# A change to a kernel

A Trainium2 kernel in raw Bass. Each change is traced through the code before it is run; then its result is given, and at the end why.

## The inputs

From the reference program:

~~~python
D_MODEL = 1024
BATCH = 1
SEQ = 512
DEPTH = 2
DEC_BATCH = 8
DEC_SEQ = 8
PAST_LEN = 256
PAGE_SIZE = 128
N_HEADS = 4
HEAD_K = 128
HEAD_V = 128
MIX_W = N_HEADS * HEAD_V
N_BRANCH = 4
CHUNK = 64
CONV_W = 4
GDN_CONV_CH = 3 * MIX_W
DIFF_DK = 64
Q_BLOCK = 128
N_KEYS = 128
N_EXPERTS = N_KEYS * N_KEYS
PEER_HEADS = 8
PEER_DK = 128
PEER_TOPK = 16
PEER_BLOCK = 256
EPS = 1e-6
SPLIT_SIZES = (MIX_W, MIX_W, MIX_W, MIX_W,
               MIX_W, MIX_W, MIX_W, MIX_W,
               GDN_CONV_CH, MIX_W, N_HEADS, N_HEADS,
               N_HEADS * 2 * DIFF_DK, N_HEADS * 2 * DIFF_DK, MIX_W,
               N_BRANCH * D_MODEL)
N_IN = sum(SPLIT_SIZES)
kernel_name = 'hybrid_retention_hgrn2_gdn_diffattn_peer_step'
~~~

The reference program's inputs, by name, type and shape:

~~~text
x_prompt: float32 [1, 512, 1024]
x_sample: float32 [8, 8, 1024]
state_ret: float32 [2, 8, 4, 128, 128]
state_hgrn: float32 [2, 8, 4, 128, 128]
state_gdn: float32 [2, 8, 4, 128, 128]
state_gdn_conv: float32 [2, 8, 3, 1536]
cache_k: float32 [2, 20, 128, 4, 2, 64]
cache_v: float32 [2, 20, 128, 4, 128]
page_table: int32 [8, 2]
norm_mix: float32 [2, 1024]
w_in: float32 [2, 1024, 11784]
ret_norm: float32 [2, 512]
hgrn_lb_logits: float32 [2, 512]
hgrn_norm: float32 [2, 512]
gdn_conv: float32 [2, 4, 1536]
gdn_a_log: float32 [2, 4]
gdn_dt_bias: float32 [2, 4]
gdn_norm: float32 [2, 512]
diff_q_norm: float32 [2, 64]
diff_k_norm: float32 [2, 64]
diff_lambda: float32 [2, 4, 64]
diff_norm: float32 [2, 512]
w_branch: float32 [2, 4, 512, 1024]
w_out: float32 [2, 1024, 1024]
norm_ffn: float32 [2, 1024]
peer_wq: float32 [2, 1024, 2048]
peer_keys: float32 [2, 8, 2, 128, 128]
peer_u: float32 [2, 16384, 1024]
peer_v: float32 [2, 16384, 1024]
~~~

## The kernel

This version passes the check below. Parts that the changes do not touch are left out, as marked.

~~~python
from contextlib import ExitStack, contextmanager
import numpy as np
import concourse.bass as bass
from concourse import mybir
F32 = mybir.dt.float32
F32R = mybir.dt.float32r
F16 = mybir.dt.float16
U32 = mybir.dt.uint32
I32 = mybir.dt.int32
ALU = mybir.AluOpType
ACT = mybir.ActivationFunctionType
AX_X = mybir.AxisListType.X
P = 128
# ... lines 14 to 16 left out
SEQ = 512
DEC_B, DEC_T = 8, 8
NS = DEC_B * DEC_T
N = SEQ + NS
TILES = 5
NP_ = TILES * P
HALF = N // 2
# ... lines 24 to 30 left out
DK = 64
EPS = 1e-6
K_SCALE = float(P) ** -0.5
S_SCALE = float(DK) ** -0.5
PH_HEADS = 8
TOPK = 16
NKEY = 128
FAR = 1e30
BANK = 512
G_SCALE = 4096.0
# ... lines 41 to 66 left out
L_NM, L_NF = 0, KD
# ... lines 68 to 87 left out
    def link(instruction):
        count[0] += 1
        instruction.then_inc(sem, 1)
        engine.wait_ge(sem, count[0])
    return link
def bank(T, b, width=BANK):
    return T.ps[:, b * BANK:b * BANK + width]
# ... lines 95 to 110 left out
def pe_ahead(nc, pe, T, s, slots, u, b, banks=1):
# ... lines 112 to 118 left out
        last = nc.tensor.matmul(bank(T, b)[:, 0:HALF], T.wr[:, slot, k, :], T.xn[:, k, a * HALF:(a + 1) * HALF],
                                start=(k == 0), stop=(k == KD - 1))
    last.then_inc(s["ahead"], 1)
def load_tile(sp, T, s, l, h, column, slot, after=0):
# ... lines 123 to 125 left out
def act_take(nc, act, T, s, u, b, dst, func=ACT.Copy, scale=1.0, dst_minus=None):
    cols = slice(u % 2 * HALF, (u % 2 + 1) * HALF)
# ... lines 128 to 130 left out
    nc.scalar.activation(dst[:, cols], bank(T, b)[:, 0:HALF], func, scale=scale).then_inc(s["taken"], 1)
def pe_value_tile(nc, T, t, b):
    for k in range(KD):
        last = nc.tensor.matmul(bank(T, b)[:, 0:2 * P], tile(T.xn[:, k, :], t), T.wtm[:, k, :],
                                start=(k == 0), stop=(k == KD - 1))
# ... lines 136 to 139 left out
def norm_stage(nc, T, l, first):
# ... lines 141 to 143 left out
    with stage(nc, *names) as (block, s):
# ... lines 145 to 154 left out
        def _(act):
# ... lines 156 to 159 left out
            act.wait_ge(s["summed"], 1)
            nc.scalar.activation(T.rs, halves(T, 0), ACT.Ln, bias=T.eps, scale=1.0 / D).then_inc(s["scaled"], 1)
            act.wait_ge(s["scaled"], 1)
            nc.scalar.activation(T.rs, T.rs, ACT.Exp, scale=-0.5).then_inc(s["rooted"], 1)
            if not first:
                for k in range(KD):
                    act.wait_ge(s["normed"], k + 1)
                    nc.scalar.copy(T.xh[:, k, :], T.xn[:, k, 0:N]).then_inc(s["high"], 1)
            if first:
# ... lines 169 to 174 left out
                nc.scalar.activation(T.ga2, T.ga2, ACT.Exp, scale=-1.0).then_inc(s["sp_exp"], 1)
# ... lines 176 to 182 left out
        def _(pe):
# ... lines 184 to 186 left out
            wide_product(nc, T, 0, lambda k: T.ones, lambda k: T.sq[:, k, :], KD).then_inc(s["summed"], 1)
# ... lines 188 to 198 left out
        def _(dve):
# ... lines 200 to 204 left out
            g0 = L_NM if first else L_NF
# ... lines 206 to 216 left out
            if first:
                lp = T.pl[:, L_LAM:L_LAM + 4 * DK].rearrange("p (a b d) -> p a b d", a=2, b=2)
                link(nc.vector.tensor_tensor(T.lprod, lp[:, :, 0, :], lp[:, :, 1, :], ALU.mult))
                nc.vector.tensor_reduce(T.lam[:, 0:2], T.lprod, AX_X, ALU.add).then_inc(s["lam_ready"], 1)
# ... lines 221 to 228 left out
                nc.vector.tensor_tensor(T.ga, ab[:, :, 0:H],
                                        T.pl[:, L_DT:L_DT + H].unsqueeze(1).to_broadcast([P, TILES, H]),
                                        ALU.add).then_inc(s["a_ready"], 1)
                dve.wait_ge(s["sp_exp"], 1)
                nc.vector.tensor_scalar(T.ga2, T.ga2, 1.0, None, ALU.add).then_inc(s["sp_in"], 1)
# ... lines 234 to 240 left out
def first_head_stage(nc, T, l):
    with stage(nc, *W_SEMS, *AHEAD, "hc_in", "values_in", "valued", "copied") as (block, s):
# ... lines 243 to 263 left out
        def _(act):
            for u in range(6):
                act_take(nc, act, T, s, u, u % 2, T.ret[u // 2], ACT.Silu if u >= 4 else ACT.Copy)
            for t in range(TILES):
                act.wait_ge(s["valued"], t + 1)
                nc.scalar.copy(T.vt[:, t, 0:2 * P], bank(T, 2 + t)[:, 0:2 * P]).then_inc(s["copied"], 1)
# ... lines 270 to 272 left out
        last = nc.tensor.matmul(T.ps[:, t * P:(t + 1) * P], T.kt[:, t, :], values(t), start=True, stop=True)
# ... lines 274 to 278 left out
        last = nc.tensor.matmul(bank(T, 2 + a), T.kt[0:NS, 4, :],
                                T.vx[0:NS, 4 * a:4 * a + 4, :], start=True, stop=True)
    last.then_inc(s["u_sample"], 1)
def pe_outputs(nc, pe, T, s, values, q_prompt, q_sample):
    for t in range(4):
        o = T.ps[:, 4 * BANK + t * P:4 * BANK + (t + 1) * P]
        nc.tensor.matmul(o, values(t), tile(T.sc, t), start=True, stop=(t == 0))
        if t:
            nc.tensor.matmul(o, T.st[:, t, :], tile(q_prompt, t), start=False, stop=True)
    nc.tensor.matmul(bank(T, 5, P), values(4), tile(T.sc, 4), start=True, stop=False)
    for b in range(DEC_B):
        last = nc.tensor.matmul(bank(T, 5)[:, b * DEC_T:(b + 1) * DEC_T], T.s_in[:, b, :],
                                q_sample[:, SEQ + b * DEC_T:SEQ + (b + 1) * DEC_T],
                                start=False, stop=(b == DEC_B - 1))
    last.then_inc(s["o_ready"], 1)
def dve_spread_values(nc, T, s, values):
    nc.vector.tensor_tensor(T.vx[0:NS], values.unsqueeze(1).to_broadcast([NS, DEC_B, P]),
                            T.general[0:NS, C_BS:C_BS + DEC_B].unsqueeze(2).to_broadcast([NS, DEC_B, P]),
                            ALU.mult).then_inc(s["vx_ready"], 1)
def dve_prompt_states(nc, dve, T, s, link, decay):
    dve.wait_ge(s["u_prompt"], 1)
    link(nc.vector.tensor_copy(T.st[:, 1, :], T.ps[:, 0:P]))
    for t in range(1, 4):
        op = nc.vector.scalar_tensor_tensor(out=T.st[:, t + 1, :], in0=T.st[:, t, :], scalar=decay[:, t:t + 1],
                                            in1=T.ps[:, t * P:(t + 1) * P], op0=ALU.mult, op1=ALU.add)
# ... lines 304 to 306 left out
def dve_sample_states(nc, dve, T, s, link, decay):
    dve.wait_ge(s["s_loaded"], 16)
    link(nc.vector.tensor_tensor(T.s_new[:], T.s_in[:], decay.unsqueeze(2).to_broadcast([P, DEC_B, P]), ALU.mult))
    dve.wait_ge(s["u_sample"], 1)
    nc.vector.tensor_tensor(T.s_new[:], T.s_new[:],
                            T.ps[:, 2 * BANK:4 * BANK].rearrange("p (s v) -> p s v", s=DEC_B),
                            ALU.add).then_inc(s["s_ready"], 1)
# ... lines 314 to 322 left out
def act_root(nc, act, T, s):
    act.wait_ge(s["o_summed"], 1)
    nc.scalar.activation(T.rs, halves(T, 6), ACT.Ln, bias=T.eps, scale=1.0 / P).then_inc(s["o_mean"], 1)
    act.wait_ge(s["o_mean"], 1)
    nc.scalar.activation(T.rs, T.rs, ACT.Exp, scale=-0.5).then_inc(s["o_root"], 1)
# ... lines 328 to 333 left out
    link(nc.vector.scalar_tensor_tensor(out=two(out), in0=two(bank(T, 4, N)), scalar=gain, in1=T.rs,
                                        op0=ALU.mult, op1=ALU.mult))
# ... lines 336 to 341 left out
def retention_stage(nc, T, l, h, slot):
# ... lines 343 to 345 left out
    with stage(nc, *W_SEMS, *AHEAD, "small_in", "scored", "turned", "sc_ready", *FINISH, *STATES) as (block, s):
# ... lines 347 to 375 left out
        def _(act):
            def take(u):
                b = 1 if u < 3 else 1 - u % 2
                if u < 2:
                    act_take(nc, act, T, s, u, b, hq, scale=K_SCALE)
# ... lines 381 to 392 left out
        def _(dve):
# ... lines 394 to 396 left out
            nc.vector.tensor_tensor(T.kt[:], bank(T, 6, NP_).rearrange("p (t k) -> p t k", t=TILES),
                                    T.hc[:, H_KD:H_KD + TILES].unsqueeze(2).to_broadcast([P, TILES, P]),
# ... lines 399 to 407 left out
def act_take_gdn(nc, act, T, s, u, b):
# ... lines 409 to 414 left out
    if a == 0:
        nc.scalar.copy(xp[:, 3:3 + HALF], bank(T, b)[:, 0:HALF]).then_inc(s["taken"], 1)
    else:
        nc.scalar.copy(xp[:, 3 + HALF:3 + SEQ], bank(T, b)[:, 0:SEQ - HALF])
        nc.scalar.copy(history(xp)[:, :, 3:3 + DEC_T],
                       bank(T, b)[:, SEQ - HALF:HALF].rearrange("p (s t) -> p s t", s=DEC_B)).then_inc(s["taken"], 1)
def hgrn_stage(nc, T, l, h, slot):
# ... lines 422 to 427 left out
    with stage(nc, *W_SEMS, *AHEAD, "lb_in", "lb_exp", "level_v", "level_a", "scored", "masked_",
# ... lines 429 to 442 left out
        def _(pe):
# ... lines 444 to 447 left out
            for t in range(TILES):
# ... lines 449 to 452 left out
                for i in range(n):
                    lhs, rhs = (ke[0], q) if i == 0 else (ke[i - 1], qf[i - 1])
                    last = nc.tensor.matmul(T.ps[:, b * BANK + i * P:b * BANK + (i + 1) * P],
# ... lines 456 to 472 left out
        def _(act):
# ... lines 474 to 476 left out
            for r in range(LEVELS):
# ... lines 478 to 480 left out
                nc.scalar.copy(blocks(qf[r + 1], r)[:, :, 0, :], blocks(qf[r], r)[:, :, 0, :])
                nc.scalar.copy(blocks(ke[r + 1], r)[:, :, 1, :], blocks(ke[r], r)[:, :, 1, :]).then_inc(s["level_a"], 1)
# ... lines 483 to 491 left out
        def _(dve):
# ... lines 493 to 498 left out
            link(nc.vector.tensor_reduce(lb[:, 2:3], lb[:, 0:2], AX_X, ALU.add))
            link(nc.vector.reciprocal(lb[:, 2:3], lb[:, 2:3]))
            link(nc.vector.tensor_scalar(lb[:, 0:2], lb[:, 0:2], lb[:, 2:3], None, ALU.mult))
            link(nc.vector.tensor_tensor(lb[:, 1:2], lb[:, 0:1], lb[:, 1:2], ALU.add))
            link(nc.vector.tensor_tensor(lb[:, 1:2], lb[:, 1:2], lb[:, 0:1], ALU.subtract))
            link(nc.vector.tensor_tensor(lb[:, 1:2], lb[:, 1:2], T.pl[:, L_LB:L_LB + 1], ALU.mult))
            link(nc.vector.tensor_scalar(lb[:, 3:4], lb[:, 1:2], -1.0, 1.0, ALU.mult, ALU.add))
            link(nc.vector.tensor_scalar(fd, f, lb[:, 3:4], lb[:, 1:2], ALU.mult, ALU.add))
# ... lines 507 to 510 left out
            for r in range(LEVELS):
# ... lines 512 to 517 left out
                wide = lambda c: pair[:, :, c].unsqueeze(2).to_broadcast([P, nb, 1 << r])
# ... lines 519 to 524 left out
                dve.sem_inc(s["level_v"], 1)
# ... lines 526 to 529 left out
            for t in range(TILES):
# ... lines 531 to 533 left out
                nc.vector.tensor_tensor(masked[:, 0:n * P], T.ps[:, b * BANK:b * BANK + n * P],
                                        T.general[:, C_MSK:C_MSK + n * P], ALU.mult).then_inc(s["masked_"], 1)
                dve.wait_ge(s["masked_"], t + 1)
                link(nc.vector.tensor_reduce(tile(T.sc, t), masked[:, 0:n * P].rearrange("p (m i) -> p i m", m=n),
                                             AX_X, ALU.add))
                dve.sem_inc(s["sc_ready"], 1)
# ... lines 540 to 545 left out
def gdn_stage(nc, T, l, h, slot, more):
# ... lines 547 to 557 left out
    col, ecol, tcol, kcol, becol = (T.cols[:, i * TILES:(i + 1) * TILES] for i in range(5))
    d8 = T.cols[:, 5 * TILES:5 * TILES + DEC_B]
# ... lines 560 to 565 left out
    with stage(nc, *W_SEMS, *AHEAD, *names, *FINISH, *STATES) as (block, s):
# ... lines 567 to 590 left out
        def _(pe):
# ... lines 592 to 599 left out
            one = lambda c: bank(T, 6)[:, c:c + 1]
            for t in range(TILES):
                nc.tensor.matmul(one(t), ut(t), T.lgh[:, t, :], start=True, stop=True)
                total = T.ones if t < 4 else T.general[:, C_BLK:C_BLK + P]
                nc.tensor.matmul(one(TILES + t), total, T.lgh[:, t, :], start=True, stop=True)
# ... lines 605 to 691 left out
        def _(act):
            def take(u):
                if u < 4:
                    act_take(nc, act, T, s, u, 3 if u == 1 else 7, T.att[u // 2])
                else:
                    act_take(nc, act, T, s, u, 7 if u < 10 else u - 10, T.ret[u // 2 - 3],
                             ACT.Silu if u >= 10 else ACT.Copy)
            take(0)
            take(1)
            for c, dst in enumerate((q, k, v)):
                act.wait_ge(s["conv_done"], c + 1)
                nc.scalar.activation(dst[:, 0:N], dst[:, 0:N], ACT.Silu).then_inc(s["silu_done"], 1)
# ... lines 704 to 706 left out
            for c, src in enumerate((q, k)):
                nc.scalar.activation(sq[c][:, 0:N], src[:, 0:N], ACT.Square).then_inc(s["sq_done"], 1)
# ... lines 709 to 711 left out
            for c in range(2):
                act.wait_ge(s["ss_ln"], c + 1)
                nc.scalar.activation(sq[c][:, 0:N], sq[c][:, 0:N], ACT.Exp, scale=-0.5).then_inc(s["ss_root"], 1)
            act.wait_ge(s["ahead"], 5)
            nc.scalar.copy(T.vt[:, 0:4, 2 * P:3 * P], bank(T, 7).rearrange("p (t v) -> p t v", t=4)
# ... lines 717 to 727 left out
            nc.scalar.copy(rt, bank(T, 4, NP_)).then_inc(s["rt_ready"], 1)
            for r in range(1, LEVELS):
                n = TILES if r < 3 else 4
                act.wait_ge(s["w_done"], r)
                nc.scalar.copy(wz[:, 0:n * P], bank(T, 0, n * P)).then_inc(s["w_out"], 1)
                if r == 1:
                    act.wait_ge(s["ahead"], 6)
                    nc.scalar.copy(T.vt[:, 4, 2 * P:3 * P], bank(T, 7, P)).then_inc(s["taken"], 1)
# ... lines 736 to 740 left out
            nc.scalar.copy(kss[:, 0:NS], bank(T, 4)[:, 0:NS]).then_inc(s["kss_copied"], 1)
            for t in range(TILES):
                act.wait_ge(s["delta_done"], t + 1)
                nc.scalar.copy(tile(delta, t), bank(T, 1, P)).then_inc(s["delta_ready"], 1)
# ... lines 745 to 753 left out
        def _(dve):
            link = chained(dve, s["chain_v"])
            wide = lambda ap: ap.unsqueeze(2).to_broadcast([P, TILES, P])
            link(nc.vector.tensor_copy(T.lgh, T.logg[:, :, bass.ds(h, 1)]))
            link(nc.vector.tensor_copy(T.bth, T.beta[:, :, bass.ds(h, 1)]))
# ... lines 759 to 763 left out
            for c, dst in enumerate((q, k, v)):
                tap = lambda j: T.ph[:, Q_CONV + 4 * c + j:Q_CONV + 4 * c + j + 1]
                ds = dst[:, SEQ:N].rearrange("p (s t) -> p s t", s=DEC_B)
                nc.vector.tensor_scalar(dst[:, 0:SEQ], xp[c][:, 0:SEQ], tap(0), None, ALU.mult)
                link(nc.vector.tensor_scalar(ds, hist(c)[:, :, 0:DEC_T], tap(0), None, ALU.mult))
                for j in range(1, 4):
                    nc.vector.scalar_tensor_tensor(out=dst[:, 0:SEQ], in0=xp[c][:, j:j + SEQ], scalar=tap(j),
                                                   in1=dst[:, 0:SEQ], op0=ALU.mult, op1=ALU.add)
                    link(nc.vector.scalar_tensor_tensor(out=ds, in0=hist(c)[:, :, j:j + DEC_T], scalar=tap(j),
                                                        in1=ds, op0=ALU.mult, op1=ALU.add))
                dve.sem_inc(s["conv_done"], 1)
            for c, dst in enumerate((q, k)):
                dve.wait_ge(s["ss_root"], c + 1)
                nc.vector.scalar_tensor_tensor(out=dst[:, 0:N], in0=dst[:, 0:N], scalar=K_SCALE if c == 0 else 1.0,
# ... lines 778 to 783 left out
            dve.sem_inc(s["cols_done"], 1)
            link(nc.vector.tensor_tensor(kcol, tcol, col, ALU.subtract))
            dve.sem_inc(s["small_done"], 1)
# ... lines 787 to 800 left out
            dve.sem_inc(s["sc_ready"], 1)
            spread = lambda i, n=TILES: mask(i).unsqueeze(1).to_broadcast([P, n, P])
            link(nc.vector.tensor_tensor(tiled(rr), tiled(bmat), spread(1), ALU.mult))
            link(nc.vector.scalar_tensor_tensor(out=tiled(rr), in0=tiled(rr), scalar=-1.0, in1=spread(0),
                                                op0=ALU.mult, op1=ALU.add))
            dve.sem_inc(s["r1_ready"], 1)
# ... lines 807 to 813 left out
            for r in range(1, LEVELS):
# ... lines 815 to 820 left out
                dve.sem_inc(s["rt_ready"], 1)
                if r == LEVELS - 1:
                    dve.sem_inc(s["level_done"], 1)
# ... lines 824 to 827 left out
            for t in range(4):
                if t == 0:
                    nc.vector.tensor_copy(tile(xr, 0), tile(bv, 0)).then_inc(s["x_ready"], 1)
                else:
                    dve.wait_ge(s["ks_done"], t)
                    nc.vector.scalar_tensor_tensor(out=tile(xr, t), in0=bank(T, 0, P), scalar=becol[:, t:t + 1],
                                                   in1=tile(bv, t), op0=ALU.mult, op1=ALU.add).then_inc(s["x_ready"], 1)
# ... lines 835 to 837 left out
                else:
                    nc.vector.scalar_tensor_tensor(out=T.st[:, t + 1, :], in0=T.st[:, t, :], scalar=tcol[:, t:t + 1],
                                                   in1=bank(T, 6, P), op0=ALU.mult, op1=ALU.add).then_inc(s["st_step"], 1)
                dve.wait_ge(s["st_step"], t + 1)
            dve.sem_inc(s["st_ready"], 1)
            dve.wait_ge(s["kss_turned"], 1)
            nc.vector.scalar_tensor_tensor(out=tile(xr, 4), in0=bank(T, 5, P), scalar=becol[:, 4:5],
                                           in1=tile(bv, 4), op0=ALU.mult, op1=ALU.add).then_inc(s["x_ready"], 1)
# ... lines 846 to 849 left out
def attention_stage(nc, T, l, h, slot, more):
# ... lines 851 to 860 left out
    mx, sm = T.cols[:, 0:2], T.cols[:, 2:4]
# ... lines 862 to 867 left out
    with stage(nc, *names, *FINISH) as (block, s):
        s["w"] = [None, None, s["w2"], s["w3"]]
        @block.sync
        def _(sp):
# ... lines 872 to 880 left out
            with sp.Fori(0, DEC_B * PAGES) as i:
                page = sp.value_load(T.pt[0:1, bass.ds(i, 1)], min_val=0, max_val=N_PHYS - 1)
                sp.dma_start(kc[:, bass.ds(i * PAGE, PAGE)], T.d["cache_k"][l, page, h]).then_inc(s["kv_in"], 16)
                sp.dma_start(vc[:, bass.ds(i * PAGE, PAGE)], T.d["cache_v"][l, page, h]).then_inc(s["kv_in"], 16)
# ... lines 885 to 893 left out
        def _(pe):
# ... lines 895 to 907 left out
            def scores(t, c):
                if t:
                    pe.wait_ge(s["biased"], 2 * (t - 1) + c + 1)
                rows = slice(c * DK, (c + 1) * DK)
                nc.tensor.matmul(bank(T, c)[:, 0:(t + 1) * P], tile(q, t)[rows], k[rows, 0:(t + 1) * P],
# ... lines 913 to 960 left out
        def _(act):
            def copy_values(t):
                act.wait_ge(s["valued"], t + 1)
                nc.scalar.copy(T.vt[:, t, 0:2 * P], bank(T, 3)[:, 0:2 * P]).then_inc(s["copied"], 1)
            for c, src in enumerate((q, k)):
                nc.scalar.activation(sq[c][:, 0:N], src[:, 0:N], ACT.Square).then_inc(s["sq_done"], 1)
            if more:
                copy_values(0)
            for c in range(2):
                act.wait_ge(s["ss_done"], c + 1)
                nc.scalar.activation(two(sq[c]), halves(T, 4 + 2 * c), ACT.Ln, bias=T.eps, scale=1.0 / DK
                                     ).then_inc(s["ss_ln"], 1)
            for c in range(2):
                act.wait_ge(s["ss_ln"], c + 1)
                nc.scalar.activation(sq[c][:, 0:N], sq[c][:, 0:N], ACT.Exp, scale=-0.5).then_inc(s["ss_root"], 1)
            if more:
                copy_values(1)
            for i, (t, c) in enumerate(rounds):
# ... lines 979 to 981 left out
                nc.scalar.activation(prob[c][:, 0:(t + 1) * P], score[c][:, 0:(t + 1) * P], ACT.Exp,
                                     bias=mx[:, c:c + 1], scale=S_SCALE, accum_out=sm[:, c:c + 1]).then_inc(s["exped"], 1)
                if c == 1:
# ... lines 985 to 987 left out
                    nc.scalar.copy(at[:, 0:(t + 1) * P], bank(T, 2)[:, 0:(t + 1) * P]).then_inc(s["at_ready"], 1)
# ... lines 989 to 991 left out
            nc.scalar.activation(prob[0][:, 0:PAST + NS], score[0][:, 0:PAST + NS], ACT.Exp, bias=mx[:, 0:1],
                                 scale=S_SCALE, accum_out=sm[:, 0:1]).then_inc(s["exped"], 1)
# ... lines 994 to 997 left out
            nc.scalar.copy(at[:, 0:PAGES * NS], bank(T, 2)[:, 0:PAGES * NS]).then_inc(s["s_at"], 1)
            nc.scalar.copy(at[0:NS, PAGES * NS:(PAGES + 1) * NS],
# ... lines 1000 to 1003 left out
        def _(dve):
            link = chained(dve, s["chain_v"])
            for c, dst in enumerate((q, k)):
                dve.wait_ge(s["ss_root"], c + 1)
                nc.vector.scalar_tensor_tensor(out=dst[:, 0:N], in0=dst[:, 0:N],
# ... lines 1009 to 1012 left out
            def softmax_input(i, c, dist, src, n):
                if i >= 2:
                    dve.wait_ge(s["exped"], min(i, 8) - 1 if i < 8 else 8)
                nc.vector.scalar_tensor_tensor(out=score[c][:, 0:n], in0=dist, scalar=slope, in1=src,
                                               op0=ALU.mult, op1=ALU.add).then_inc(s["biased"], 1)
# ... lines 1018 to 1036 left out
            nc.vector.tensor_tensor(qm.rearrange("p (a t) -> p a t", t=NS),
                                    q[:, SEQ:N].unsqueeze(1).to_broadcast([P, 2 * (DEC_B + 1), NS]),
# ... lines 1039 to 1048 left out
            link(nc.vector.tensor_tensor(T.cols[:, 4:5], T.ph[:, Q_DN:Q_DN + 1], T.pl[:, L_OL:L_OL + 1], ALU.mult))
            dve_finish(nc, dve, T, s, link, T.cols[:, 4:5], slot, None)
# ... lines 1051 to 1055 left out
def merge_stage(nc, T, l):
    with stage(nc, "w_even", "w_odd", "w_free", "gated", "sig_done", "added", "chain_v") as (block, s):
        w_in = (s["w_even"], s["w_odd"])
# ... lines 1059 to 1065 left out
        def _(pe):
            pe.sem_inc(s["w_free"], 2)
# ... lines 1068 to 1085 left out
        def _(dve):
            dve.sem_inc(s["added"], 2)
            with dve.Fori(0, KD) as m:
                for b in range(4):
# ... lines 1090 to 1095 left out
                    else:
# ... lines 1097 to 1100 left out
                        out = T.ma if b < 3 else two(T.mt[:, bass.ds(m, 1), :].rearrange("p a n -> p (a n)"))
                        nc.vector.tensor_tensor(out, T.ma, T.sg[i], ALU.add).then_inc(s["added"], 1)
def out_stage(nc, T, l):
    with stage(nc, "w_even", "w_odd", "x_in", "produced", "added", "x_out") as (block, s):
        w_in = (s["w_even"], s["w_odd"])
# ... lines 1106 to 1116 left out
        def _(pe):
            pe.sem_inc(s["produced"], 2)
# ... lines 1119 to 1125 left out
        def _(dve):
            dve.sem_inc(s["added"], 2)
            dve.wait_ge(s["x_in"], 16)
            with dve.Fori(0, KD // 2) as g:
                for i in range(2):
                    dve.wait_ge(s["produced"], 2 * g + i + 3)
                    row = two(T.h[:, bass.ds(2 * g + i, 1), :].rearrange("p a n -> p (a n)"))
                    nc.vector.tensor_tensor(row, row, halves(T, 2 * i), ALU.add).then_inc(s["added"], 1)
# ... lines 1134 to 1137 left out
CH = 32
CHUNKS = N // CH
GT = 8
BEATS = CH // GT
# ... lines 1142 to 1152 left out
def split_product(nc, T, out, slot, a):
    cols = slice(a * HALF, (a + 1) * HALF)
    for k in range(KD):
        for wp, xp in ((T.wh, T.xh), (T.wh, T.xl), (T.wl, T.xh)):
            last = nc.tensor.matmul(out, wp[:, slot, k, :], xp[:, k, cols],
                                    start=(k == 0 and wp is T.wh and xp is T.xh),
                                    stop=(k == KD - 1 and wp is T.wl))
    return last
def lookup_stage(nc, T, l):
    LOW = -3.0e38
    LOOPS = CHUNKS // 2
# ... lines 1164 to 1170 stand in the diff
        w_out = (s["w_even"], s["w_odd"])
        @block.gpsimd
        def _(pool):
            nc.gpsimd.iota(T.iota[:], pattern=[[1, P]], base=0, channel_multiplier=0,
                           allow_small_or_imprecise_dtypes=True).then_inc(s["counted"], 1)
        @block.sync
        def _(sp):
# ... lines 1178 to 1202 left out
            def beats(cc, last):
                for i in range(2):
                    for b in range(BEATS):
                        k = 8 * cc + BEATS * i + b
                        at = BEATS * i + b
# ... lines 1208 to 1212 left out
                                         ).then_inc(raw_in[slot], 16)
                        sp.wait_ge(s["drained"], TILES_STATIC + k + 2)
                        if b:
                            sp.dma_start(T.d["gd"][U_STATIC // 4 + 2 * cc + i, :, b - 1], T.go[:, b - 1]
                                         ).then_inc(g_out[b - 1], 16)
# ... lines 1218 to 1224 stand in the diff
                beats(cc, False)
            beats(LOOPS - 1, True)
            sp.wait_ge(s["drained"], TILES_ALL + 2)
            sp.dma_start(T.d["gd"][HALVES - 1, :, 3], T.go[:, 3]).then_inc(g_out[3], 16)
# ... lines 1229 to 1233 left out
        def _(pe):
            def product(n, par, slot):
                pe.wait_ge(s["low"], n + 1)
                pe.wait_ge(s["drained"], n + 1)
                for a in range(2):
                    last = split_product(nc, T, bank(T, 2 * par + a)[:, 0:HALF], slot, a)
                last.then_inc(s["used"], 1)
            def scores(j):
                pe.wait_ge(s["keys_in"], 16)
                pe.wait_ge(s["drained"], query_tile(j) + 3)
                pe.wait_ge(s["kept"], j + 1)
                for t in range(TILES):
                    last = nc.tensor.matmul(tile(bank(T, 4 + 2 * (j % 2), NP_), t), tile(T.qt[j % 2], t),
                                            T.keys[:, j, :], start=True, stop=True)
# ... lines 1248 to 1261 stand in the diff
                    scores(is_query[n - 1])
            pe.wait_ge(s["found"], 1)
            for z in range(3):
                if z == 2:
# ... lines 1266 to 1269 left out
            def beats(cc):
                for i in range(2):
                    for b in range(BEATS):
                        k = 8 * cc + BEATS * i + b
                        product(TILES_STATIC + k, b % 2, b % WRING)
                        sums(k, b % 2)
            with pe.Fori(0, LOOPS) as cc:
                beats(cc)
        @block.scalar
        def _(act):
# ... lines 1280 to 1286 stand in the diff
                nc.scalar.copy(T.wh[:, slot], T.raw[:, slot]).then_inc(s["high"], 1)
            def keep(j):
                act.wait_ge(s["scored"], j + 1)
                h = j // 2
                if h >= 2:
                    act.wait_ge(s["topped"], h - 1)
                nc.scalar.copy(T.scr[:, h % 2, :, j % 2, :], bank(T, 4 + 2 * (j % 2), NP_).rearrange(
                    "p (t k) -> p t k", t=TILES)).then_inc(s["kept"], 1)
            act.sem_inc(s["used"], WRING)
            for n in range(LEAD):
                high(n, n // WRING + 1, n % WRING)
            for n in range(TILES_STATIC):
# ... lines 1299 to 1302 left out
                src = halves(T, 2 * (n % 2))
                if n in is_query:
# ... lines 1305 to 1307 left out
                    nc.scalar.copy(two(T.qt[j % 2]), src).then_inc(s["drained"], 1)
                else:
# ... lines 1310 to 1312 left out
                    nc.scalar.activation(two(T.go[:, r % 4]), src, ACT.Gelu).then_inc(s["drained"], 1)
# ... lines 1314 to 1316 left out
            def beats(cc, last):
                for i in range(2):
                    for b in range(BEATS):
                        k = 8 * cc + BEATS * i + b
                        n = TILES_STATIC + k
                        if not last or BEATS * i + b + LEAD < 8:
                            more = (TILES_STATIC + BEATS * i + b + LEAD) // WRING + 1
                            high(n + LEAD, 2 * cc + more, (b + LEAD) % WRING)
                        act.wait_ge(s["used"], n + WRING + 1)
                        act.wait_ge(g_out[b], 16 * (2 * cc) + 16 * (U_STATIC // 4 + i))
# ... lines 1327 to 1338 stand in the diff
                beats(cc, False)
# ... lines 1340 to 1346 stand in the diff
            link = chained(dve, s["chain_v"])
            v = nc.vector
            def low(n, slot):
                dve.wait_ge(s["high"], n + 1)
                nc.vector.tensor_tensor(T.wl[:, slot], T.raw[:, slot], T.wh[:, slot].bitcast(F32),
                                        ALU.subtract).then_inc(s["low"], 1)
            def lows(first, count):
# ... lines 1354 to 1360 stand in the diff
                for r in range(2):
                    part = slice(8 * r, 8 * r + 8)
                    v.memset(T.spare, 0.0)
                    for j in rows:
                        last = v.max(values[:, j, part], scores[:, j, :])
# ... lines 1366 to 1369 left out
                    for j in rows:
# ... lines 1371 to 1374 left out
                    if r == 0:
                        v.memset(T.spare, 0.0)
                        for j in rows:
# ... lines 1378 to 1380 left out
            shape = [P, TILES, TOPK, TOPK]
            flat = lambda ap: ap.rearrange("p t k -> p (t k)")
            iota = T.iota[:, 0:TOPK].unsqueeze(1).to_broadcast([P, TILES * TOPK, TOPK])
            for h in range(PH_HEADS):
# ... lines 1385 to 1389 left out
                dve.sem_inc(s["topped"], 1)
                nc.vector.tensor_copy(T.i1f, T.i1u)
                side = T.t1.rearrange("p (t z) a -> p t z a", z=2)
                link(nc.vector.tensor_tensor(
                    T.cand.rearrange("p t (a b) -> p t a b", a=TOPK), side[:, :, 0, :].unsqueeze(3).to_broadcast(shape),
                    side[:, :, 1, :].unsqueeze(2).to_broadcast(shape), ALU.add))
# ... lines 1396 to 1404 left out
                for z, place in enumerate((T.paf, T.pbf)):
                    link(nc.vector.tensor_tensor(eq, flat(place).unsqueeze(2).to_broadcast([P, TILES * TOPK, TOPK]),
                                                 iota, ALU.is_equal))
                    link(nc.vector.tensor_tensor(eq4, eq4, sidei[:, :, z, :].unsqueeze(2).to_broadcast(shape), ALU.mult))
                    link(nc.vector.tensor_reduce(T.found[:, z, :, h * TOPK:(h + 1) * TOPK], eq4, AX_X, ALU.add))
# ... lines 1410 to 1412 left out
            rows = [P, TILES * PH_HEADS, TOPK]
            link(nc.vector.tensor_copy(T.gs, t2[:, :, 0]))
            nc.vector.tensor_tensor(t2, t2, T.gs.unsqueeze(2).to_broadcast(rows), ALU.subtract
                                    ).then_inc(s["exp_in"], 1)
            dve.wait_ge(s["exped"], 1)
            link(nc.vector.tensor_reduce(T.gs, t2, AX_X, ALU.add))
            link(nc.vector.reciprocal(T.gs, T.gs))
            link(nc.vector.scalar_tensor_tensor(
                out=T.found[:, 2].rearrange("p t (h k) -> p (t h) k", k=TOPK), in0=t2, scalar=G_SCALE,
                in1=T.gs.unsqueeze(2).to_broadcast(rows), op0=ALU.mult, op1=ALU.mult))
            dve.sem_inc(s["found"], 1)
            lows(n, 1)
            for z in range(3):
                dve.wait_ge(s["turned"], z + 1)
                nc.vector.tensor_copy(T.ix[:, z, :], bank(T, 4 + 2 * (z % 2), NP_)).then_inc(s["tail"], 1)
# ... lines 1428 to 1452 stand in the diff
def value_stage(nc, T, l):
    LOOPS = BLOCKS // 2 - 1
    TOTAL = STEPS * BLOCKS
    with stage(nc, "h_in", "h_out", "w0", "w1", "g0", "g1", "v0", "v1", "v2", "v3", "weighed", "a_high", "a_low",
               "v_high", "v_low", "v_used", "evicted") as (block, s):
        w_in = (s["w0"], s["w1"])
        g_in = (s["g0"], s["g1"])
        v_in = (s["v0"], s["v1"], s["v2"], s["v3"])
        @block.sync
        def _(sp):
# ... lines 1463 to 1494 left out
            for g in range(2):
                rows = slice(4 * g, 4 * g + 4)
                sp.wait_ge(s["evicted"], 12 + 6 * (2 * BLOCKS - 2 + g) + 6)
                sp.dma_start(T.d["xs"][rows].rearrange("m p n -> p m n"), T.h[:, rows]).then_inc(s["h_out"], 16)
                sp.dma_start(T.d["y"][rows].rearrange("m p n -> p m n"), T.h[:, rows]).then_inc(s["h_out"], 16)
            sp.wait_ge(s["h_out"], 64)
        @block.tensor
        def _(pe):
            def step(p, b, x):
# ... lines 1504 to 1509 left out
                for m in range(4):
                    if first:
                        pe.wait_ge(s["evicted"], 6 * q + (6, 7, 9, 10)[m])
# ... lines 1513 to 1528 left out
        def _(act):
            act.sem_inc(s["v_used"], 4)
            def v_high(p, x):
# ... lines 1532 to 1534 left out
                nc.scalar.copy(T.vh[:, x % 4], T.vr[:, x % 4]).then_inc(s["v_high"], 1)
            def a_high(p, b, row):
                act.wait_ge(s["weighed"], 2 * p + row // 4 + 1)
                nc.scalar.copy(T.gh[:, b * ROWS + row, :], T.gb[:, row // 4, row % 4, :]).then_inc(s["a_high"], 1)
# ... lines 1539 to 1556 left out
        def _(dve):
            dve.sem_inc(s["evicted"], 12)
            def weigh(p, part):
                dve.wait_ge(w_in[part], 16 * p + 16)
                dve.wait_ge(g_in[part], 16 * p + 16)
                rows = T.gb[:, part].rearrange("p r (c n) -> p r c n", n=CH)
                nc.vector.tensor_tensor(rows, rows, T.wb[:, part].rearrange("p c r n -> p r c n"), ALU.mult
# ... lines 1564 to 1568 left out
                                        ALU.subtract).then_inc(s["a_low"], 1)
            def v_low(p, x):
                dve.wait_ge(s["v_high"], STEPS * p + x + 1)
                nc.vector.tensor_tensor(T.vl[:, x % 4], T.vr[:, x % 4], T.vh[:, x % 4].bitcast(F32),
                                        ALU.subtract).then_inc(s["v_low"], 1)
# ... lines 1574 to 1589 stand in the diff
            for x in range(LEAD):
                v_low(0, x)
            weigh(0, 1)
            for row in range(2, ROWS):
                a_low(0, 0, row)
# ... lines 1595 to 1615 left out
def program(nc, d):
    T = Memory()
    T.d = d
    with ExitStack() as keep:
        def sb(ctx, name, shape, dt=F32, side=None):
            return ctx.enter_context(nc.sbuf_tensor(name, shape, dt, side=side))
        T.ps = keep.enter_context(nc.psum_tensor("ps", [P, 8 * BANK], F32))
        core = sb(keep, "core", [P, 2, P])
        T.ident, T.ones = core[:, 0, :], core[:, 1, :]
        T.eps = sb(keep, "eps", [P, 1])[:]
# ... lines 1626 to 1636 left out
        with nc.Fori(0, DEPTH) as l, ExitStack() as layer:
            with ExitStack() as ctx:
# ... lines 1639 to 1643 left out
                with ExitStack() as sub:
# ... lines 1645 to 1658 left out
                    T.cols = sb(sub, "cols", [P, 40])
# ... lines 1660 to 1667 left out
                    T.lgh = small[:, 96:101].unsqueeze(2)
                    T.bth = small[:, 104:109].unsqueeze(2)
# ... lines 1670 to 1700 left out
                    norm_stage(nc, T, l, False)
            with ExitStack() as ctx:
                T.raw = sb(ctx, "raw", [P, WRING, KD, P])
                T.wh = sb(ctx, "wh", [P, WRING, KD, P], F32R)
                T.wl = sb(ctx, "wl", [P, WRING, KD, P], F32R)
# ... lines 1706 to 1714 stand in the diff
                qt = sb(ctx, "qt", [P, 2, NP_])
                T.qt = [qt[:, i, :] for i in range(2)]
                T.scr = sb(ctx, "scr", [P, 2, TILES, 2, NKEY])
                T.t1 = sb(ctx, "t1", [P, 2 * TILES, TOPK])[:]
                T.i1u = sb(ctx, "i1u", [P, 2 * TILES, TOPK], U32)[:]
# ... lines 1720 to 1732 left out
            with ExitStack() as ctx:
                T.h = sb(ctx, "h3", [P, KD, N])
                T.wb = sb(ctx, "wb", [P, 2, CHUNKS, 4, CH])
# ... lines 1736 to 1742 left out
def br_slot(b, h):
    return bass.ds(4 * b + h, 1)
# ... lines 1745 to 1800 left out
def lay_out(i):
# ... lines 1802 to 1808 left out
    kt = lambda m: m.reshape(m.shape[0], KD, P, -1).transpose(0, 2, 1, 3)
# ... lines 1810 to 1815 left out
    cols = (rq, rk, rg, hq, hf, hg, gq, gk, gv, gg, dq, dk, dv)
    a["w_cm"] = c(np.stack([np.stack([kt(w[:, :, at(o, h)]) for o in cols], 1) for h in range(H)], 1))
# ... lines 1818 to 1857 left out
def kernel(**inputs):
# ... lines 1859 to 1863 left out
    for name, a in arrays.items():
        d[name] = nc.dram_tensor(f"in_{name}", a.shape, mybir.dt.from_np(a.dtype), kind="ExternalInput").ap()
    for name, shape in _OUTS.items():
        d[name] = nc.dram_tensor(f"out_{name}", shape, F32, kind="ExternalOutput").ap()
    d["xs"] = nc.dram_tensor("residual", (KD, P, N), F32, kind="Internal").ap()
    d["wd"] = nc.dram_tensor("coefficients", (HALVES, P, CHUNKS, 4, CH), F32, kind="Internal").ap()
# ... lines 1870 to 1884 left out
~~~

## The check

Each version is built for the chip and then run in the instruction-level simulator with its race detector on. The run must end, and the outputs must be finite and agree with the reference within bounds. A version can fail by a data race, a semaphore race, a deadlock, NaN or inf, wrong values, a read of memory that it has not written, or a refusal by the build. The simulator fills memory that was never written with NaN and refuses most reads of bytes that still belong to an earlier tile.

## Change 1, to the kernel above

~~~diff
--- before.py
+++ after.py
@@ -1164,7 +1164,7 @@
     is_query = {query_tile(j): j for j in range(2 * PH_HEADS)}
     with stage(nc, "raw0", "raw1", "raw2", "raw3", "keys_in", "high", "low", "used", "drained", "scored", "kept",
                "topped", "zeroed", "counted", "cast", "chain_v", "exp_in", "exped", "found", "turned", "tail",
-               "g0", "g1", "g2", "g3", "idx_ready", "eq_ready", "rows", "summed", "evicted", "w_even", "w_odd"
+               "g0", "g1", "g2", "g3", "idx_ready", "eq_ready", "rows", "summed", "halved", "evicted", "w_even", "w_odd"
                ) as (block, s):
         raw_in = (s["raw0"], s["raw1"], s["raw2"], s["raw3"])
         g_out = (s["g0"], s["g1"], s["g2"], s["g3"])
@@ -1218,7 +1218,7 @@
                         else:
                             sp.dma_start(T.d["gd"][U_STATIC // 4 + 2 * cc + i - 1, :, 3], T.go[:, 3]
                                          ).then_inc(g_out[3], 16)
-                    sp.wait_ge(s["evicted"], 2 * BEATS * (2 * cc + i) + 2 * BEATS + 4)
+                    sp.wait_ge(s["evicted"], BEATS * (2 * cc + i) + BEATS + 1)
                     sp.dma_start(T.d["wd"][:, :, 2 * cc + i].rearrange("b p r n -> p b (r n)"),
                                  T.wt[:, i].rearrange("p (b r) n -> p b (r n)", r=4)).then_inc(w_out[i], 16)
             with sp.Fori(0, LOOPS - 1) as cc:
@@ -1248,14 +1248,12 @@
                 last.then_inc(s["scored"], 1)
             def sums(k, par):
                 pe.wait_ge(s["rows"], k + 1)
-                pe.wait_ge(s["evicted"], 2 * k + 2)
+                pe.wait_ge(s["evicted"], k + 1)
                 for g in range(GT):
-                    out = bank(T, 4 + 2 * par + g // 4)[:, g % 4 * P:(g % 4 + 1) * P]
-                    for z in range(2):
-                        last = nc.tensor.matmul(out, T.oh[:, par, 0, g], T.oh[:, par, 1 + z, g],
-                                                start=(z == 0), stop=(z == 1))
-                    if g % 4 == 3:
-                        last.then_inc(s["summed"], 1)
+                    out = bank(T, 4 + g // 2)[:, g % 2 * 2 * P:(g % 2 + 1) * 2 * P]
+                    last = nc.tensor.matmul(out.rearrange("p (z e) -> p z e", z=2), T.oh[:, par, 0, g // 2, :, g % 2],
+                                            T.oh[:, par, 1:3, g // 2, :, g % 2], start=True, stop=True)
+                last.then_inc(s["summed"], 1)
             for n in range(TILES_STATIC):
                 product(n, n % 2, n % WRING)
                 if n - 1 in is_query:
@@ -1280,7 +1278,6 @@
             act.wait_ge(s["zeroed"], 1)
             act.sem_inc(s["drained"], 2)
             act.sem_inc(s["kept"], 2)
-            act.sem_inc(s["evicted"], 4)
             def high(n, loads, slot):
                 act.wait_ge(raw_in[slot], 16 * loads)
                 act.wait_ge(s["used"], n + 1)
@@ -1327,12 +1324,13 @@
                         nc.scalar.activation(two(T.go[:, b]), halves(T, 2 * (b % 2)), ACT.Gelu).then_inc(s["drained"], 1)
                         if b == 0:
                             act.wait_ge(w_out[i], 16 * cc + 16)
+                        act.wait_ge(s["summed"], k + 2)
                         for z in range(2):
-                            act.wait_ge(s["summed"], 2 * k + z + 5)
                             cols = slice(GT * b + 4 * z, GT * b + 4 * z + 4)
-                            nc.scalar.activation(T.wt[:, i, :, cols].rearrange("p e n -> p n e"),
-                                                 bank(T, 4 + 2 * (b % 2) + z).rearrange("p (n e) -> p n e", n=4),
-                                                 ACT.Copy, scale=1.0 / G_SCALE).then_inc(s["evicted"], 1)
+                            half = nc.scalar.copy(T.wt[:, i, :, cols].rearrange("p e n -> p n e"),
+                                                  T.ps[:, (4 + 2 * z) * BANK:(6 + 2 * z) * BANK].rearrange(
+                                                      "p (t z e) -> p t z e", t=4, z=2)[:, :, 0, :])
+                        half.then_inc(s["halved"], 1)
             act.sem_inc(w_out[0], 16)
             act.sem_inc(w_out[1], 16)
             with act.Fori(0, LOOPS - 1) as cc:
@@ -1340,7 +1338,8 @@
             beats(LOOPS - 1, True)
         @block.vector
         def _(dve):
-            dve.sem_inc(s["summed"], 4)
+            dve.sem_inc(s["evicted"], 1)
+            dve.sem_inc(s["summed"], 1)
             for i in range(2):
                 last = nc.vector.memset(T.qt[i], 0.0)
             last.then_inc(s["zeroed"], 1)
@@ -1354,7 +1353,7 @@
                 for n in range(first, first + count):
                     low(n, n % WRING)
             dve.wait_ge(s["counted"], 1)
-            link(nc.vector.tensor_copy(T.iota_x, T.iota[:]))
+            link(nc.vector.tensor_copy(T.iota_x[:], T.iota[:].unsqueeze(2).to_broadcast([P, P, 2])))
             lows(0, LEAD + 1)
             def best(values, idx, scores, n, plan):
                 rows = range(scores.shape[1])
@@ -1428,25 +1427,37 @@
             dve.wait_ge(s["tail"], 3)
             nc.vector.tensor_tensor(T.ix[:, 3, :], bank(T, 4, NP_), T.ix[:, 2, :], ALU.subtract).then_inc(s["tail"], 1)
             dve.wait_ge(s["tail"], 4)
+            def pick(c, i):
+                nc.vector.tensor_copy(T.ck[:, i], T.ix[:, :, bass.ds(c * CH, CH)]).then_inc(s["idx_ready"], 1)
+                dve.wait_ge(s["idx_ready"], c + 1)
+            def one_hots(k, i, b):
+                o = b % 2
+                shape = [P, GT // 2, P, 2]
+                numbers = T.iota_x[:].unsqueeze(1).to_broadcast(shape)
+                one = lambda z: T.ck[:, i, z, GT * b:GT * (b + 1)].rearrange("p (q r) -> p q r", r=2).unsqueeze(2
+                                                                            ).to_broadcast(shape)
+                nc.vector.tensor_tensor(T.eq2[:, o], numbers, one(1), ALU.is_equal).then_inc(s["eq_ready"], 1)
+                nc.vector.tensor_tensor(T.oh[:, o, 0], numbers, one(0), ALU.is_equal)
+                dve.wait_ge(s["eq_ready"], k + 1)
+                nc.vector.tensor_tensor(T.oh[:, o, 1], T.eq2[:, o], one(2), ALU.mult)
+                nc.vector.tensor_tensor(T.oh[:, o, 2], T.eq2[:, o], one(3), ALU.mult).then_inc(s["rows"], 1)
+            pick(0, 0)
+            one_hots(0, 0, 0)
             def beats(cc, last):
                 for i in range(2):
-                    nc.vector.tensor_copy(T.ck[:, i], T.ix[:, :, bass.ds((2 * cc + i) * CH, CH)]
-                                          ).then_inc(s["idx_ready"], 1)
-                    dve.wait_ge(s["idx_ready"], 2 * cc + i + 1)
                     for b in range(BEATS):
                         k = 8 * cc + BEATS * i + b
-                        o = b % 2
-                        one = lambda z: T.ck[:, i, z, GT * b:GT * (b + 1)].unsqueeze(2).to_broadcast([P, GT, P])
-                        numbers = T.iota_x.unsqueeze(1).to_broadcast([P, GT, P])
-                        dve.wait_ge(s["summed"], 2 * k + 2)
-                        nc.vector.tensor_tensor(T.eq2[:, o], numbers, one(1), ALU.is_equal
-                                                ).then_inc(s["eq_ready"], 1)
-                        nc.vector.tensor_tensor(T.oh[:, o, 0], numbers, one(0), ALU.is_equal)
-                        dve.wait_ge(s["eq_ready"], k + 1)
-                        nc.vector.tensor_tensor(T.oh[:, o, 1], T.eq2[:, o], one(2), ALU.mult)
-                        nc.vector.tensor_tensor(T.oh[:, o, 2], T.eq2[:, o], one(3), ALU.mult).then_inc(s["rows"], 1)
+                        if not last or BEATS * i + b + 1 < 8:
+                            if b == BEATS - 1:
+                                pick(2 * cc + i + 1, 1 - i)
+                            dve.wait_ge(s["summed"], k + 1)
+                            one_hots(k + 1, i if b < BEATS - 1 else 1 - i, (b + 1) % BEATS)
                         if not last or BEATS * i + b + LEAD < 8:
                             low(TILES_STATIC + k + LEAD, (b + LEAD) % WRING)
+                        dve.wait_ge(s["halved"], k + 1)
+                        parts = T.ps[:, 4 * BANK:8 * BANK].rearrange("p (t z e) -> p t z e", t=GT, z=2)
+                        rows = T.wt[:, i, :, GT * b:GT * (b + 1)].rearrange("p e n -> p n e")
+                        nc.vector.tensor_tensor(rows, rows, parts[:, :, 1, :], ALU.add).then_inc(s["evicted"], 1)
             with dve.Fori(0, LOOPS - 1) as cc:
                 beats(cc, False)
             beats(LOOPS - 1, True)
@@ -1574,16 +1585,17 @@
             def evict(p, b, g):
                 dve.wait_ge(s["v_used"], STEPS * p + ROWS * g + ROWS + 4)
                 at = 6 * (2 * b + g)
+                add = lambda psum, dst: nc.vector.scalar_tensor_tensor(out=dst, in0=psum, scalar=1.0 / G_SCALE, in1=dst,
+                                                                       op0=ALU.mult, op1=ALU.add)
                 for pair in range(2):
                     m = 4 * g + 2 * pair
                     src = lambda j: bank(T, (at + 3 * pair + j) % 8)
                     dst = T.h[:, m, 0:320]
-                    nc.vector.tensor_tensor(dst, dst, src(0)[:, 0:320], ALU.add).then_inc(s["evicted"], 1)
+                    add(src(0)[:, 0:320], dst).then_inc(s["evicted"], 1)
                     dst = T.h[:, m:m + 2, 320:N]
-                    nc.vector.tensor_tensor(dst, dst, src(1).rearrange("p (m n) -> p m n", m=2), ALU.add
-                                            ).then_inc(s["evicted"], 1)
+                    add(src(1).rearrange("p (m n) -> p m n", m=2), dst).then_inc(s["evicted"], 1)
                     dst = T.h[:, m + 1, 0:320]
-                    nc.vector.tensor_tensor(dst, dst, src(2)[:, 0:320], ALU.add).then_inc(s["evicted"], 1)
+                    add(src(2)[:, 0:320], dst).then_inc(s["evicted"], 1)
             weigh(0, 0)
             for row in range(2):
                 a_low(0, 0, row)
@@ -1706,9 +1718,9 @@
                 T.go = sb(ctx, "go", [P, 4, N])
                 T.ix = sb(ctx, "ix", [P, 4, NP_], F16)
                 T.ck = sb(ctx, "ck", [P, 2, 4, CH], F16)
-                T.iota_x = sb(ctx, "iota_x", [P, P], F16)[:]
-                T.eq2 = sb(ctx, "eq2", [P, 2, GT, P], F16)
-                T.oh = sb(ctx, "oh", [P, 2, 3, GT, P], F16)
+                T.iota_x = sb(ctx, "iota_x", [P, P, 2], F16)
+                T.eq2 = sb(ctx, "eq2", [P, 2, GT // 2, P, 2], F16)
+                T.oh = sb(ctx, "oh", [P, 2, 3, GT // 2, P, 2], F16)
                 T.wt = sb(ctx, "wt", [P, 2, NKEY, CH])
                 T.iota = sb(ctx, "iota", [P, P])
                 T.keys = sb(ctx, "keys", [P, 2 * PH_HEADS, P])[:]
~~~

### Trace

1. Hunks in order.
 - The semaphore list gains `halved`.
 - The SP threshold on `evicted` becomes `BEATS * (2 * cc + i) + BEATS + 1`.
 - `sums` now issues one 256-column matmul per token, over banks 4 to 7, with one `summed` increment per beat.
 - ACT drops its `evicted` preset.
 - ACT then copies part z=0 into `T.wt` and increments `halved`.
 - DVE presets `evicted` and `summed` to 1.
 - `T.iota_x` is filled as pairs.
 - DVE gets `pick` and `one_hots`, runs one beat ahead, and adds part z=1 into `T.wt`.
 - The value stage's `evict` multiplies by `1.0 / G_SCALE`.
 - `iota_x`, `eq2` and `oh` change shape.

2. Shapes of the one-hots. `shape` is [128, 4, 128, 2].
 - `numbers` is [P,128,2] broadcast over q.
 - `one(z)` takes 8 tokens as q=4, r=2 and broadcasts over the 128 values.
 - Token g sits at [g//2, :, g%2], which is exactly what `sums` reads.
 - Three free dims on a DVE `tensor_tensor` already occur in the `T.cand` add, with broadcasts of the same kind.
 - `iota_x` is written whole by the linked `tensor_copy` of `T.iota`, after `counted`; 0 to 127 are exact in fp16.

3. Matmul operands. The stationary operand is [128,128] with step 2. The moving operand `T.oh[:, par, 1:3, g // 2, :, g % 2]` is [128,2,128]. The output is 256 fp32.
 - For g=0 the output is bank 4, columns 0 to 255; g=1 gives bank 4, 256 to 511; g=7 gives bank 7, 256 to 511. None crosses a bank.
 - Could `start=True` for g=1 spoil g=0 in the same bank? The Trainium skill's PSUM page says that flag clears the has_written bits, not the data. No later matmul accumulates onto g=0, so its values stand.

4. Read-out layout. For ACT z=0 the slice is banks 4 and 5 as (t=4, z=2, e=128), part 0: tokens 0 to 3. For z=1 it is banks 6 and 7: tokens 4 to 7. The destinations are columns `GT*b+4z` onward.
 - DVE reads `parts[:, :, 1, :]`, shape [128,8,128], against `rows` of the same shape; t is g. It has one PSUM input and one SBUF input, and writes in place over identical addresses.
 - High plus low parts, formerly accumulated on PE, are now summed in fp32 by DVE. The value is 4096 times larger than before.

5. Is the scale restored everywhere? `T.wt` goes to `wd`, then `T.wb`, then the product with `T.gb`, then the high and low split, then PSUM. `evict` computes psum/4096 + dst for all three pieces of each pair. The shapes are [P,320], [P,2,256] and [P,320], as before. The residual `dst` is not scaled. 4096 is a power of two, so the split is unaffected.

6. `evicted` counts. The preset is 1, then one per DVE add. `sums(0)` needs 1, met by the preset. `sums(1)` needs 2, so add 0 is done; `sums(71)` needs 72, so add 70 is done. SP after chunk c needs 4c+5, and adds 0 to 4c+3 give 1+4c+4. For c=17 that is 73 = 1+72. Preset and adds are all increments from DVE, in order.

7. `summed` counts. The preset is 1, one per beat from PE. ACT beat k needs k+2, so `sums(k)` is done. DVE before `one_hots(k+1)` needs k+1, so `sums(k-1)` is done, the last reader of `oh[(k+1)%2]`. At k=0 slot 1 has no earlier reader. Can the preset and a PE increment swap? PE's first increment follows `rows`, which DVE raises after its preset, so they are ordered.

8. `one_hots` lookahead. Calls run 0, 1, ..., 71; the last beat is excluded by `BEATS * i + b + 1 < 8`.
 - `eq_ready` is awaited at k+1 inside the call, matching one increment per call. `rows` k+1 at PE matches too.
 - Parity: `(b + 1) % BEATS % 2` equals (k+1)%2, and PE uses b%2.
 - Does `eq2[o]` get overwritten under its readers? The wait for `sums(k-1)` implies `rows` k, thus `one_hots(k-1)` finished.

9. `pick`. Call 0 precedes the loop, then c=1 at k=3 into slot 1, c=2 at k=7 into slot 0 (cc=0, i=1), and c=17 at the last trip's i=0. The `idx_ready` wait c+1 counts 1 to 18. Before `pick(2,0)` at k=7, `ck[0]` was last read by `one_hots(3)`; beat 6 waited `summed` 7, so `sums(5)` and `rows` 6 came earlier. The slice ends at 17*32+32=576, inside 640. `ix` is complete by `tail` 4.

10. PSUM collisions in banks 4 to 7. PE's write of beat k ends before ACT reads, by `summed`. ACT's two copies end before DVE reads, by `halved` on the second; the PSUM page calls the ScalarE queue strict FIFO, and completion of the first copy before the second is the ordering `act_take_gdn` likewise uses for its paired copies. That resemblance alone is not a proof, but the in-order single engine makes the second copy's completion the later one. DVE's read ends before PE rewrites, by `evicted`. Products use banks 0 to 3. The DVE tail reads of bank 4 and 6 precede `rows` through `dve.wait_ge(s["tail"], 4)`.

11. `T.wt` reuse. ACT waits `w_out[i]` at 16*cc+16 when b==0, so the previous DMA from that slot has landed before the copies. DVE's add follows `halved`, hence also that wait. SP's store follows the add of the chunk's fourth beat, which follows ACT's copies.

12. Deadlock question: DVE now holds `halved` k+1 at the end of beat k.
 - That needs ACT beat k, which needs `sums(k)`, which needs `rows` k+1 (issued one beat before) and add k-1 (already passed).
 - It also needs `product` n, whose `low` was raised LEAD beats earlier, and `drained` n+1, met by tile n-2.
 - `low(n+LEAD)` precedes the `halved` wait and needs only ACT's `high(n+LEAD)`, at the start of ACT beat k.
 - SP's chunk-end wait formerly required ACT beat 4c+3, including the same `high`; DVE's `low` of that tile adds no further load. SP's raw-slot wait is left out. The graph runs forward in k.

13. First and last trips. Beat 0: `one_hots(0)` is issued without waiting on PE; `summed` 1 lets `one_hots(1)` go. Beat 71: no pick, no one-hot, no `low`, then `halved` 72 and the final add; SP sees 73.

14. Space and semaphores. `iota_x` grows by 256 bytes per partition; `eq2` and `oh` keep their sizes. The full total is not formable from the printed lines. There is one semaphore more, against the 256 on the core, of which some are reserved.

15. Weighing. Counts, slots, layouts and the moved scale all agree. The riskiest new access is DVE's read of banks 4 to 7 with its in-place add to `T.wt`; `dve.wait_ge(s["halved"], k + 1)` closes it against ACT, and `pe.wait_ge(s["evicted"], k + 1)` against PE. The forecast is a pass, with residual risk in left-out lines.

Verdict before the run: it passes the check (chance of passing: 88 in 100).

### Result

The version passed the check. It also gave the right result on a Trainium2 chip.

## Why change 1 passed

A near version deadlocked:

~~~text
DeadlockException: Deadlock detected!
simulate(): machine quiescent with 27 timeline(s) still parked — deadlock:
  core 0 I-10012: parked on SemWait { wait: SyncWait { sync_type: semaphore, id: 201, ant_name: Some("evicted"), wait_mode: sem_ge_reg, wait_value: None, wait_reg: Some("PE_tmp_10008") }, receive_overhead_ns: 29 }
  core 0 I-10689: parked on SemWait { wait: SyncWait { sync_type: semaphore, id: 199, ant_name: Some("summed"), wait_mode: sem_ge_reg, wait_value: None, wait_reg: Some("Activation_tmp_10686") }, receive_overhead_ns: 8 }
[cut]
~~~

From that version to this one:

~~~diff
--- before.py
+++ after.py
@@ -1328,8 +1328,8 @@
                         for z in range(2):
                             cols = slice(GT * b + 4 * z, GT * b + 4 * z + 4)
-                            last = nc.scalar.copy(T.wt[:, i, :, cols].rearrange("p e n -> p n e"),
+                            half = nc.scalar.copy(T.wt[:, i, :, cols].rearrange("p e n -> p n e"),
                                                   T.ps[:, (4 + 2 * z) * BANK:(6 + 2 * z) * BANK].rearrange(
                                                       "p (t z e) -> p t z e", t=4, z=2)[:, :, 0, :])
-                        last.then_inc(s["halved"], 1)
+                        half.then_inc(s["halved"], 1)
             act.sem_inc(w_out[0], 16)
             act.sem_inc(w_out[1], 16)
~~~

The easiest place to break it is the name that holds ACT's second copy. ACT's `beats(cc, last)` takes `last` as a flag, read in every beat by `if not last or BEATS * i + b + LEAD < 8:`, which decides whether `high(n + LEAD, ...)` is emitted. The line `half = nc.scalar.copy(` leaves that flag alone.

The near version assigned the copy to `last`. By the code's own Python scoping, the first beat traced under `beats(cc, False)` replaces False with an instruction object, taken as true. Later beats with `BEATS * i + b + LEAD` at 8 or more then lose their `high`. DVE's own `last` is still False, so it still issues `low(TILES_STATIC + k + LEAD, ...)`, which waits on `high`.

Likely chain: DVE stops in that `low`, before its add raises `evicted`. PE then stops in `sums` at `pe.wait_ge(s["evicted"], k + 1)`, and ACT at `act.wait_ge(s["summed"], k + 2)`. The message names PE's register on `evicted` and ACT's on `summed`; DVE's entry is not in the shown part. The only lines that differ are the rename.

With `half`, each `low` has its `high`, and the new counts (`evicted` and `summed` preset to 1, one increment per beat) balance over 72 beats.

The trace in hindsight. Step 12 decided the case: it saw that `low(n+LEAD)` stands before the `halved` wait and needs ACT's `high(n+LEAD)`. It took that `high` as emitted in every beat and did not check that the guard's `last` keeps its value, the very point on which the near version failed. Step 10 rested on an inference, that the first copy completes before the second; the accepted run and the right result on the chip show no harm from it, though neither proves the order. Step 12 left SP's raw-slot wait open and step 14 the space total; the pass settles both for this version.

To carry over. When a change captures an instruction in a variable inside a function that builds several beats, check that the name is not also a parameter tested by a later beat, here the flag that decides whether a producer another engine waits for is emitted.
